# A change to a kernel

A Trainium2 kernel in raw Bass. Each change is traced through the code before it is run; then its result is given, and at the end why.

## The inputs

From the reference program:

~~~python
D_MODEL = 1024
BATCH = 1
SEQ = 1024
DEPTH = 1
DEC_BATCH = 8
DEC_SEQ = 1
PAST_LEN = 4096
PAGE_SIZE = 128
N_GROUPS = 4
W_GRP = D_MODEL // N_GROUPS
HEAD_DIM = 64
H_A = W_GRP // HEAD_DIM
H_C = W_GRP // HEAD_DIM
H_M = 4
HEAD_DIM_M = W_GRP // H_M
G_B = 4
GB_DIM = W_GRP // G_B
CHUNK = 128
QBLK = 128
C_PAIRS = ((128, 1), (512, 4), (2048, 16))
C_WIN = 2048
N_MEM = 256
N_BUCKETS = 32
MAX_DIST = 2048
CONV_W = 3
D_FF = ((8 * D_MODEL // 3 + 127) // 128) * 128
FORGET_BIAS_MEAN = 2.0
EPS = 1e-6
NEG = -1e30
PROJ_WIDTHS = (W_GRP, W_GRP, W_GRP, H_A, W_GRP, W_GRP, W_GRP, W_GRP, W_GRP, W_GRP)
D_IN = sum(PROJ_WIDTHS)
kernel_name = 'hybrid_fox_sgu_dilated_mem_decoder_step'
_drawn_inputs = setup_inputs
def setup_inputs(seed: int = 0) -> dict:
    key = jax.random.key(seed)
    ks = iter(jax.random.split(key, 40))
    def nrm(shape, scale=1.0):
        return scale * jax.random.normal(next(ks), shape, jnp.float32)
    n_pages = PAST_LEN // PAGE_SIZE
    n_used = DEC_BATCH * n_pages
    n_pool = n_used + (n_used + 3) // 4
    cw = min(C_WIN, PAST_LEN)
    page_table = jax.random.permutation(next(ks), n_pool)[:n_used].reshape(DEC_BATCH, n_pages).astype(jnp.int32)
    return {
        'x_prompt': nrm((BATCH, SEQ, D_MODEL)),
        'x_sample': nrm((DEC_BATCH, DEC_SEQ, D_MODEL)),
        'mem_prompt': nrm((BATCH, N_MEM, D_MODEL)),
        'cache_a_k': nrm((DEPTH, n_pool, PAGE_SIZE, H_A, HEAD_DIM)),
        'cache_a_v': nrm((DEPTH, n_pool, PAGE_SIZE, H_A, HEAD_DIM)),
        'cache_a_logf': jax.nn.log_sigmoid(FORGET_BIAS_MEAN + nrm((DEPTH, n_pool, PAGE_SIZE, H_A))),
        'cache_c_k': nrm((DEPTH, DEC_BATCH, cw, H_C, HEAD_DIM)),
        'cache_c_v': nrm((DEPTH, DEC_BATCH, cw, H_C, HEAD_DIM)),
        'cache_mem_k': nrm((DEPTH, DEC_BATCH, N_MEM, H_M, HEAD_DIM_M)),
        'cache_mem_v': nrm((DEPTH, DEC_BATCH, N_MEM, H_M, HEAD_DIM_M)),
        'state_ffn_conv': nrm((DEPTH, DEC_BATCH, CONV_W - 1, 2 * D_FF)),
        'page_table': page_table,
        'norm_mix': 1.0 + nrm((DEPTH, D_MODEL), 0.02),
        'w_in': nrm((DEPTH, D_MODEL, D_IN), D_MODEL ** -0.5),
        'b_forget': FORGET_BIAS_MEAN + nrm((DEPTH, H_A), 0.5),
        'qk_gain': 1.0 + nrm((DEPTH, 6, HEAD_DIM), 0.02),
        'w_spatial': nrm((DEPTH, G_B, CHUNK, CHUNK), CHUNK ** -0.5),
        'b_spatial': 1.0 + nrm((DEPTH, G_B, CHUNK), 0.1),
        'rel_bias': nrm((N_BUCKETS, H_C), 0.1),
        'norm_mem': 1.0 + nrm((DEPTH, D_MODEL), 0.02),
        'w_mem_kv': nrm((DEPTH, D_MODEL, 2 * W_GRP), D_MODEL ** -0.5),
        'norm_out': 1.0 + nrm((DEPTH, D_MODEL), 0.02),
        'w_out': nrm((DEPTH, D_MODEL, D_MODEL), D_MODEL ** -0.5),
        'norm_ffn': 1.0 + nrm((DEPTH, D_MODEL), 0.02),
        'w_up': nrm((DEPTH, D_MODEL, 2 * D_FF), D_MODEL ** -0.5),
        'conv_w': nrm((DEPTH, CONV_W, 2 * D_FF), CONV_W ** -0.5),
        'conv_b': nrm((DEPTH, 2 * D_FF), 0.02),
        'w_down': nrm((DEPTH, D_FF, D_MODEL), D_FF ** -0.5),
    }
def setup_inputs(seed=0):
    import zlib
    import numpy as np
    out = dict(_drawn_inputs(seed))
    spreads = {}
    factors = {'norm_mix': 2.825,
     'norm_mem': 2.837,
     'norm_out': 3.573,
     'norm_ffn': 2.936,
     'conv_b': 5.106}
    for name, (base, spread) in spreads.items():
        noise = np.random.default_rng([zlib.crc32(name.encode()), seed]).standard_normal(out[name].shape)
        drawn = base * np.exp(spread * noise) if base else spread * noise
        out[name] = jnp.asarray(drawn.astype(out[name].dtype))
    for name, factor in factors.items():
        out[name] = (out[name] * factor).astype(out[name].dtype)
    return out
~~~

## The kernel

This version passes the check below. Parts that the changes do not touch are left out, as marked.

~~~python
import math
import numpy as np
import concourse.bass as bass
from concourse import mybir
from concourse.alu_op_type import AluOpType as ALU
from contextlib import ExitStack
P = 128
DM, SEQ, NSAMP, NMEM = 1024, 1024, 8, 256
COLS = NSAMP + SEQ
KC = DM // P
NT = SEQ // P
WG, HD, NH = 256, 64, 4
DFF = 2816
FT = DFF // P
NGRP = FT // 2
PAGES, PSZ, NPOOL = 32, 128, 320
# ... lines 17 to 19 left out
CH = 344
NR = 2 * SEQ - 1 + P - SEQ
BLK = [(0, 512), (512, 260), (772, 512), (1284, 512), (1796, 512)]
ATT, DIL, MEMG = 0, 1, 2
# ... lines 24 to 72 left out
def build(nc, t):
# ... lines 74 to 78 left out
    with ctx:
        base = (nc.sbuf_base + 31) // 32 * 32
        end = 229344
        cur = [base]
        def at(name, shape, dt=f32, off=None):
            size = int(np.prod(shape[1:])) * 4
            size = (size + 31) // 32 * 32
            o = cur[0] if off is None else off
            if off is None:
                cur[0] += size
            assert o + size <= end, (name, o + size - end)
            return nc.alloc_sbuf_tensor_at(name, list(shape), dt, offset=o), o + size
# ... lines 91 to 95 left out
        rstd_off = cur[0]
# ... lines 97 to 107 left out
        cend = cur[0]
        sbase, o = at("sbase", [P, 2 * FT, NSAMP], f32, cfree + 4160)
        assert o <= cend, (o, cend)
        hhi = keep("hhi", [P, KC, COLS], f32r)
        hoff = cur[0] - KC * COLS * 4
        hlo = keep("hlo", [P, KC, COLS], f32r)
# ... lines 114 to 123 left out
        R = cur[0]
# ... lines 125 to 182 left out
        HC = 258
        H2 = 2 * HC
        Q = R
        x2off = end - KC * COLS * 4
        x2 = at("x2", [P, KC, COLS], f32, x2off)[0]
        XP = {0: 0, 3: 1, 4: 2, 1: 3, 5: 4, 6: 5, 2: 6, 7: 7}
# ... lines 189 to 191 left out
        wohi, o5 = at("wohi", [P, 2, KC, P], f32r, att0 + 256); wolo, o5 = at("wolo", [P, 2, KC, P], f32r, o5)
# ... lines 193 to 195 left out
        b11h, o6 = at("b11h", [P, 4, H2], f32r, Q); b11l, o6 = at("b11l", [P, 4, H2], f32r, o6)
        t1h, o6 = at("t1h", [P, 4, H2], f32r, o6); t1l, o6 = at("t1l", [P, 4, H2], f32r, o6)
        b21h, o6 = at("b21h", [P, 4, H2], f32r, o6); b21l, o6 = at("b21l", [P, 4, H2], f32r, o6)
        set0 = o6
# ... lines 200 to 203 left out
        hlr = at("hlr", [P, KC, COLS], f32, hoff + KC * COLS * 4)[0]
        conv0 = o6
        ua, o6 = at("ua", [P, COLS], f32, o6); ug, o6 = at("ug", [P, COLS], f32, o6)
        va, o6 = at("va", [P, COLS], f32, o6); vg, o6 = at("vg", [P, COLS], f32, o6)
        set1 = o6
        uph[1], o6 = at("uph1", [P, 7, 512], f32r, o6); upl[1], o6 = at("upl1", [P, 7, 512], f32r, o6)
        upr.append(at("upr1", [P, 7, 512], f32, o6 - 14336)[0])
        spare = o6
        assert set0 >= o5 and spare + 8192 <= end
        sqx, o5 = at("sqx", [P, COLS], f32, conv0); sacc, o5 = at("sacc", [P, COLS], f32, o5)
        onesf, o5 = at("onesf", [P, P], f32, o5)
        hgl = at("hgl", [P, COLS + H2], f32, set1 - 6208)[0]
        wost1b, o5 = at("wost1b", [P, KC, P], f32, set1 - 6208 + 576)
        assert o5 <= set1
        stT, o5 = at("stT", [P, 2 * FT, 2, NSAMP], f32, set1 + 544)
        assert o5 <= x2off
        p1c, o5 = at("p1c", [P, H2], f32, cfree); u2c, o5 = at("u2c", [P, H2], f32, o5)
        assert o5 <= cfree + 4160
# ... lines 222 to 244 stand in the diff
            return ca[0:rows, a:b]
        def pv(name, rows=P):
            a, b = PR[name]
# ... lines 248 to 262 left out
        scr_x2 = dram("scr_x2", (KC, P, COLS))
        scr_act = dram("scr_act", (FT, P, COLS))
        scr_rs = dram("scr_rs", (COLS,))
        sems = {}
        def S(name):
            if name not in sems:
                sems[name] = ctx.enter_context(nc.semaphore(name))
            return sems[name]
# ... lines 271 to 278 left out
        WID = [w for _, w in BLK] + [512]
        NORM = {0: (0, 8, 0), 3: (0, 8, 2), 4: (256, 4, 4), 5: (0, 4, 5)}
        COPY = {1: (0, 256), 4: (0, 256), 5: (256, 256)}
# ... lines 282 to 292 left out
        def xwhere(i):
            c0, w = ((516, NMEM), (0, 516), (516, 516))[i // 8]
# ... lines 295 to 297 left out
        TOK = [(t["mem"][0:P], P, 9), (t["mem"][P:2 * P], P, 10), (t["x_sample"], NSAMP, 0)] + \
# ... lines 299 to 301 left out
        def xtotal(i):
            return 16 * (i // 7 + 1)
# ... lines 304 to 340 left out
        NKA = NSAMP * PAGES // 4
# ... lines 342 to 345 left out
        def load_pages(sp, pool, seq, group, slot, pages=range(4), dst=ring, sem="ring_ld"):
# ... lines 347 to 361 left out
        NCM = len(cm)
        def cm_load(sp, dst, i, sem, key):
            g, c, b0 = cm[i]
            if g == DIL:
                src = ck_rows(t["cache_c_" + key], c, b0)
                n = CROWS[c]
            else:
                src = t["cache_mem_" + key][0, b0:b0 + 4, c * P:(c + 1) * P].rearrange("b r h e -> r b (h e)")
# ... lines 370 to 375 left out
        VCOL = [slice(0, HD + 1), slice(HD + 1, 2 * HD + 2)]
        DORD = [4, 5, 6, 7, 0, 1, 2, 3]
        S3_, S1_, S2_, S4_, A11_, A12_, A22_ = range(7)
        PROD = [("P1", 0)]
        for p in range(FT):
            PROD += [("P5", p), ("P6", p), ("P2", p), ("P7", p)] + ([("P1", p + 1)] if p + 1 < FT else []) \
                + [("P4", p), ("P3", p)]
        p_no = {x: n + 1 for n, x in enumerate(PROD)}
        NPROD = len(PROD)
# ... lines 385 to 394 stand in the diff
        OCOL = {ATT: 0, DIL: WG, MEMG: 3 * WG}
        ALTERNATE = [7, 0, 6, 1, 5, 2, 4, 3]
        ALTERNATE_0 = [6, 0, 7, 1, 5, 2, 4, 3]
# ... lines 398 to 401 left out
        def prep_piece(H, s):
            if H + 1 >= len(HEADS):
                return None
            return (PREP_TWO if two(H + 1) else PREP_MEM).get(s)
# ... lines 406 to 420 left out
        NVA = NSAMP * PAGES // 4
# ... lines 422 to 434 left out
        for k_ in range(32, NVA):
            v_step[k_] = max(v_step[k_], M0 + 6)
        V_AT = {}
        for k_, g_ in enumerate(v_step):
            V_AT.setdefault(g_, []).append(k_)
        def v_total(k):
# ... lines 441 to 446 stand in the diff
                SET_END[v_step[k_]] = SET_END.get(v_step[k_], []) + [(vset(k_)[0], k_)]
        K_STEP = {1 + 2 * i: NKP + i for i in range(NKA - NKP)}
        GMAX = [(0, 0, 16, 7, 256), (0, 16, 32, 1, 0), (1, 0, 32, 1, 0), (2, 0, 32, 1, 0)]
        TURN_MAX = {3: 0, 33: 1, 46: 2, 57: 3}
        SEND_MAX = {4: 0, 34: 1, 47: 2, 59: 3}
        CMK_AT = {33 + 2 * i + (2 if i >= 6 else 0): i for i in range(NCM)}
        block = ctx.enter_context(nc.Block())
        @block.sync
        def _(sp):
            sp.dma_start(prm_a[:, :], t["prm"][:, 0:PR["gain"][1]]).then_inc(S("prm_ld"), 16)
            def w_load(q):
                b, kc = divmod(q, KC)
                b -= 1
                src = t["w_in"][0, kc * P:(kc + 1) * P, BLK[b][0]:BLK[b][0] + WID[b]] if b >= 0 else \
# ... lines 461 to 464 left out
            def x_load(i):
                c, w, kc, _ = xwhere(i)
# ... lines 467 to 481 left out
            def tok_load(i):
                src, n, _ = TOK[i]
# ... lines 484 to 676 left out
            upL, dnL = t["w_upL"], t["w_down"]
# ... lines 678 to 680 left out
            def raw(p, slot):
# ... lines 682 to 699 left out
            for d in range(KC):
                x2_store(d)
                if d == KC - 1:
                    sp.wait_ge(S("mv_lo"), 12)
                    sums_load(1)
                    plain_load(1)
                if 4 <= d + 3 < KC:
                    sp.wait_ge(S("wo_split"), d + 2)
                    sp.dma_start(wost(d + 3)[:, :, :], t["w_outL"][DORD[d + 3]]).then_inc(S(f"wgt_ld{(d + 3) % 2}"), 16)
# ... lines 709 to 712 left out
            sp.dma_start(rstd_bc[:, :], bass.AP(scr_rs.tensor, scr_rs.offset, [[0, P], [1, COLS]])).then_inc(S("mid_ld"), 16)
            def act_store(p):
                sp.wait_ge(S("gated"), p + 1)
# ... lines 716 to 774 stand in the diff
            def wait(self, name, c):
                if c > self.cur.get(name, 0):
# ... lines 777 to 780 left out
        def wait_zo_free(e, k):
            n = prompt_no[k]
            if n >= 4:
# ... lines 784 to 786 left out
                done = sum(n_out[x[0]] for x in prompt_no if prompt_no[x] % 4 == n % 4 and prompt_no[x] < n and x[0] != 2)
# ... lines 788 to 790 left out
        def OBANK(x, r):
            b0 = (0, 2, 6, 0, 3, 6, 3, 6, 6)[x]
            v = ps[:, b0:b0 + 2, 0:4 * r]
            return v.rearrange("p b (k c) -> p b k c", k=4)
        def ocols(buf, x):
            tt = XT[x]
            c0, r = (0, NSAMP) if tt == "S" else (NSAMP + tt * P, P)
            return buf[:, :, c0:c0 + r].rearrange("p (b k) c -> p b k c", b=2)
        OPART = (slice(0, NSAMP + 3 * P), slice(NSAMP + 3 * P, NSAMP + 6 * P), slice(NSAMP + 6 * P, COLS))
        def U3(par):
            return ps[:, 3 * par:3 * par + 3, 0:CH]
        def c3(ap):
            return ap.rearrange("p (b c) -> p b c", b=3)
        @block.tensor
        def _(pe):
# ... lines 806 to 1151 left out
            def seven(name, p, slot, lhs, rhs, first, before=None):
                for i in range(4):
# ... lines 1154 to 1156 left out
                    for ch in range(2):
                        out = ps[:, 2 * slot + ch, 0:HC]
                        cs = slice(ch * HC, (ch + 1) * HC)
                        hi_, lo_ = uph[p % 2][:, lhs, i * P:(i + 1) * P], upl[p % 2][:, lhs, i * P:(i + 1) * P]
# ... lines 1161 to 1167 left out
            T1 = lambda i: (t1h[:, i, :], t1l[:, i, :])
            V = lambda i: (hhi[:, i, half1], hlo[:, i, half1])
            T3 = lambda i: (hhi[:, i, half2], hlo[:, i, half2])
            B22 = lambda i: (hhi[:, 4 + i, half1], hlo[:, 4 + i, half1])
            T4 = lambda i: (hhi[:, 4 + i, half2], hlo[:, 4 + i, half2])
# ... lines 1173 to 1180 left out
            for p in range(FT):
# ... lines 1182 to 1191 left out
                else:
                    pe.wait_ge(S("x2_add"), KC)
                seven("P2", p, slotW[p], A12_, B21, True, (14, 14, 14, 15) if f0 else None)
                if f0:
                    pe.wait_ge(S("stat"), KC)
                    for c in range(KC + 1):
                        a = slice(c, c + KC * (P - 1) + 1, KC) if c < KC else slice(COLS - P, COLS)
                        m = pe.matmul(ps[:, 6, c:c + 1], sacc[:, a], onesf[:, 0:1], start=True, stop=True)
                    m.then_inc(S("ms_pe"), 1)
                pe.wait_ge(S("copied"), 3 * p + 2)
                seven("P7", p, slotX[p], S3_, T3, False)
                if p + 1 < FT:
                    p1(p + 1)
                pe.wait_ge(S("copied"), 3 * p + 3)
# ... lines 1206 to 1242 stand in the diff
                w = WAT[q // KC]
                act.wait_ge(S(f"stage_ld{q % 4}"), 16 * (q // 4 + 1))
                if q >= NW:
                    act.wait_ge(S("w_used"), q - NW + 1)
                act.activation(whi[:, wslot(q), 0:w], wst[:, q % 4, 0:w], ACT.Copy).then_inc(S("w_hi"), 1)
            def x_hi(i):
                act.wait_ge(xsem(i), xtotal(i))
# ... lines 1250 to 1252 left out
                act.activation(hhi[:, kc, c], xslot(i), ACT.Copy, scale=gain[:, g, kc:kc + 1]).then_inc(S("x_hi"), 1)
            def tok_square(i):
                _, n, c = TOK[i]
# ... lines 1256 to 1524 left out
            def x_high(dst, src):
                act.activation(dst, src, ACT.Copy).then_inc(S("mv_hi"), 1)
# ... lines 1527 to 1620 left out
            def affine_g(p):
                act.wait_ge(S("c_sum"), 5 * p + 3)
# ... lines 1623 to 1626 left out
            def affine_a(p):
                act.wait_ge(S("c_sum"), 5 * p + 5)
                if p:
                    act.wait_ge(S("act_st"), 16 * p)
                tails(ua, p)
                affine(va, ua, p)
# ... lines 1633 to 1687 stand in the diff
            def link(ins):
                chain[0] += 1
                ins.then_inc(S("dve_chain"), 1)
# ... lines 1691 to 2083 left out
                link(dve.tensor_tensor(by_head(prod8[:, 1, :]), by_head(prod8[:, 1, :]), bc(pv("b0", 8)), ALU.add))
# ... lines 2085 to 2228 left out
            def c2(ap):
                return ap.rearrange("p (b c) -> p b c", b=2)
# ... lines 2231 to 2258 left out
            def x_low(dst, src, hi_, high=None):
                lows[0] += 1
                dve.wait_ge(S("mv_hi"), high or lows[0])
                dve.tensor_tensor(dst, src, hi_.bitcast(f32), ALU.subtract).then_inc(S("mv_lo"), 1)
# ... lines 2263 to 2282 left out
                dve.tensor_tensor(raw(S4_), raw(A12_), raw(S2_), ALU.subtract).then_inc(S("s_vec"), 1)
# ... lines 2284 to 2286 left out
                dve.tensor_tensor(upl[p % 2][:, a:b, :], upr[p % 2][:, a:b, :], uph[p % 2][:, a:b, :].bitcast(f32), ALU.subtract).then_inc(S("st_lo"), 1)
# ... lines 2288 to 2356 left out
                dve.tensor_tensor(c2(ua[:, half1]), slot2(slotW[p]), c2(p1c[:, :]), ALU.add).then_inc(S("c_sum"), 1)
            def c22(p):
                dve.wait_ge(S("copied"), 3 * p + 3)
                dve.tensor_tensor(c2(ug[:, half2]), slot2(slotY[p]), c2(ug[:, half2]), ALU.add).then_inc(S("c_sum"), 1)
# ... lines 2361 to 2370 left out
            def c12(p):
                dve.wait_ge(S("p_done"), p_no["P3", p])
                dve.wait_ge(S("copied"), 3 * p + 2)
                dve.tensor_tensor(c2(ua[:, half2]), slot2(slotY[p]), c2(u2c[:, :]), ALU.add).then_inc(S("c_sum"), 1)
                dve.wait_ge(S("c_sum"), 5 * p + 4)
                dve.tensor_tensor(ua[:, :], ua[:, :], rstd_bc[:, :], ALU.mult).then_inc(S("c_sum"), 1)
            def sample(p, u, v, ft, n):
                dve.scalar_tensor_tensor(out=v[:, 0:NSAMP], in0=u[:, 0:NSAMP], scalar=conv[:, 2, ft:ft + 1],
                                         in1=sbase[:, ft, :], op0=ALU.mult, op1=ALU.add).then_inc(S("tap"), 1)
            def taps(p, u, v, ft, n):
                dve.wait_ge(S("aff"), 2 * p + n)
                dve.scalar_tensor_tensor(out=v[:, NSAMP + 1:COLS], in0=u[:, NSAMP:COLS - 1], scalar=conv[:, 1, ft:ft + 1],
                                         in1=v[:, NSAMP + 1:COLS], op0=ALU.mult, op1=ALU.add).then_inc(S("tap"), 1)
                dve.wait_ge(S("tap"), 6 * p + 1 + 2 * n)
                dve.scalar_tensor_tensor(out=v[:, NSAMP + 2:COLS], in0=u[:, NSAMP:COLS - 2], scalar=conv[:, 0, ft:ft + 1],
                                         in1=v[:, NSAMP + 2:COLS], op0=ALU.mult, op1=ALU.add).then_inc(S("tap"), 1)
            def gated(p):
# ... lines 2388 to 2400 stand in the diff
                    dve.wait_ge(S("act_st"), 16 * p)
                sample(p, ua, va, p, 2)
            def sample_g(p):
                dve.wait_ge(S("c_sum"), 5 * p + 3)
                sample(p, ug, vg, FT + p, 1)
            for c in range(FT):
                more = c + 1 < FT
                if c:
                    c12(c - 1)
# ... lines 2410 to 2423 stand in the diff
                if c:
                    gated(c - 1)
                else:
                    dve.wait_ge(S("ms_cp"), 1)
                    dve.reciprocal(rstd_bc[:, 0:KC + 1], rstd_bc[:, 0:KC + 1]).then_inc(S("stat"), 1)
# ... lines 2429 to 2478 stand in the diff
            chain = [1]
            def inverse_rms(out, src, width, done, value):
                r = src.shape[0]
                n = src.shape[1]
                pool.tensor_scalar(out, src, 1.0 / width, EPS, ALU.mult, ALU.add).then_inc(S("pool_chain"), 1)
                chain[0] += 1
                pool.wait_ge(S("pool_chain"), chain[0])
                pool.tensor_tensor(out, out, nhalf[0:r, 0:n], ALU.pow).then_inc(S(done), 1)
# ... lines 2487 to 2551 left out
            def add_sums(p):
                raw = upr[p % 2]
                pool.wait_ge(S("s_raw"), 16 * (p + 1))
                pool.wait_ge(S("w_raw"), 48 * (p + 1))
                if p == 1:
                    pool.wait_ge(S("mv_lo"), 18)
                pool.tensor_tensor(raw[:, S1_, :], raw[:, S3_, :], raw[:, A22_, :], ALU.add).then_inc(S("s_sum"), 1)
                pool.wait_ge(S("s_sum"), 2 * p + 1)
# ... lines 2560 to 2574 stand in the diff
           conv_w, conv_b, w_down):
    import concourse.bacc as bacc
    from concourse.bass_utils import run_bass_kernel_spmd as run
# ... lines 2578 to 2627 left out
~~~

## The check

Each version is built for the chip and then run in the instruction-level simulator with its race detector on. The run must end, and the outputs must be finite and agree with the reference within bounds. A version can fail by a data race, a semaphore race, a deadlock, NaN or inf, wrong values, a read of memory that it has not written, or a refusal by the build. The simulator fills memory that was never written with NaN and refuses most reads of bytes that still belong to an earlier tile.

## Change 1, to the kernel above

~~~diff
--- before.py
+++ after.py
@@ -222,23 +222,33 @@
         t4b = [at(f"t4b{i}", [P, H2], f32, (cfree, cfree + 2080, u10_0 + 4096)[i])[0] for i in range(3)]
         def wost(d):
             return wost0 if d % 2 == 0 else wost1 if d == 1 else wost1b
-        fh = []
-        for n, o5 in ((0, Q), (1, Q + 8256), (2, set0), (3, set0 + 8256), (4, Q + 16512), (5, Q + 24768), (6, Q + 33024),
-                      (7, Q + 41280), (12, set1), (13, set1 + 8256), (14, set1 + 16512), (19, conv0), (20, conv0 + 8256),
-                      (21, base)):
-            h_, o6 = at(f"fh{n}", [P, COLS], f32r, o5)
-            fh.append((n, h_[:, :], at(f"fl{n}", [P, COLS], f32r, o6)[0][:, :], at(f"fr{n}", [P, COLS], f32, o6)[0][:, :]))
-        fh = {n: (h_, l_, r_) for n, h_, l_, r_ in fh}
-        for j in range(KC):
-            fh[8 + j if j < 4 else 11 + j] = (hhi[:, j, :], hlo[:, j, :], hlr[:, j, :])
-        dst2 = [spare, set0 + 16512]
-        dnh, dnl, dnr = [], [], []
-        for n in range(2):
-            h_, o6 = at(f"dnh{n}", [P, 1024], f32r, dst2[n])
-            dnh.append(h_)
-            dnl.append(at(f"dnl{n}", [P, 1024], f32r, o6)[0])
-            dnr.append(at(f"dnr{n}", [P, 1024], f32, o6)[0])
-        yst = at("yst", [P, COLS], f32, base + 8256)[0]
+        HK = FT // 2
+        A0, A1, A2, A3 = hoff, hoff + 4 * 4128, hoff + KC * COLS * 4, hoff + KC * COLS * 4 + 4 * 4128
+        act_off = [Q + 4128 * i for i in range(4)] + [Q + 33024 + 4128 * i for i in range(4)] + \
+            [A0 + 4128 * i for i in range(4)] + [A2 + 4128 * i for i in range(4)] + [A3 + 4128 * i for i in range(4)] + \
+            [A1, A1 + 4128]
+        act_t = [at(f"act{f}", [P, COLS], f32, act_off[f])[0] for f in range(FT)]
+        wa_off = [Q + 16512 + 2048 * k for k in range(8)] + [set1 + 11 * 2048 + 2048 * i for i in range(3)]
+        w_a = [at(f"wa{k}", [P, 512], f32, wa_off[k])[0] for k in range(HK)]
+        w_b = [at(f"wb{k}", [P, 512], f32, set1 + 2048 * k)[0] for k in range(HK)]
+        bh, bl, wh, wl, wr = [], [], [], [], []
+        for n, o5 in enumerate((set0, set0 + 8256, set0 + 16512, spare)):
+            h_, o6 = at(f"bh{n}", [P, H2], f32r, o5)
+            bh.append(h_)
+            h_, o6 = at(f"bl{n}", [P, H2], f32r, o6)
+            bl.append(h_)
+            h_, o6 = at(f"wh{n}", [P, 512], f32r, o6)
+            wh.append(h_)
+            wr.append(at(f"wr{n}", [P, 512], f32, o6)[0])
+            h_, o6 = at(f"wl{n}", [P, 512], f32r, o6)
+            wl.append(h_)
+        xq0, o6 = at("xq0", [P, 4, H2], f32, A1 + 2 * 4128)
+        assert o6 == A2
+        xq1, o6 = at("xq1", [P, 4, H2], f32, conv0)
+        xq2, o6 = at("xq2", [P, 4, H2], f32, o6)
+        assert o6 == set1
+        u_p1, o6 = at("u_p1", [P, 4, H2], f32, rstd_off)
+        assert o6 <= cend
         ps = ctx.enter_context(nc.psum_tensor("ps", [P, 8, 512], f32))
         def cv(name, rows=P):
             a, b = CA[name]
@@ -385,10 +395,46 @@
         slotX, slotY, slotW, slotF = [0], [1], [2], [3]
         for p in range(FT):
             slotX.append(slotF[p]); slotY.append(slotW[p]); slotW.append(slotX[p]); slotF.append(slotY[p])
-        GRAN = [((0, 1), f, f + 4) for f in (0, 4, 8, 12)] + [((d,), 16, FT) for d in (0, 1)] \
-            + [((d,), a, b) for d in range(2, KC) for a, b in ((0, 8), (8, 15), (15, FT))]
-        NG = len(GRAN)
-        g_end = {d: max(n for n in range(NG) if d in GRAN[n][0]) for d in range(KC)}
+        PHASE = ["P1", "P2", "P6", "P7", "P4", "P5", "P3"]
+        NSTEP = len(PHASE) * HK
+        def step_of(phase, k):
+            return PHASE.index(phase) * HK + k
+        def col_half(c):
+            return slice(0, H2) if c == 0 else slice(H2, COLS)
+        def operand(st):
+            ph, k = PHASE[st // HK], st % HK
+            f = k if ph in ("P1", "P6", "P7", "P5") else HK + k
+            return act_t[f][:, col_half(1 if ph in ("P7", "P3") else 0)]
+        def weight(st):
+            ph, k = PHASE[st // HK], st % HK
+            return (w_a[k] if ph in ("P1", "P7") else w_b[k] if ph == "P5" else wr[st % 4])[:, :]
+        RING_NO = {}
+        for ph_ in ("P1", "P2", "P6", "P4", "P3"):
+            for k_ in range(HK):
+                RING_NO[step_of(ph_, k_)] = len(RING_NO)
+        POOL_NO = {}
+        for name_ in ("T3", "T2"):
+            for k_ in range(HK):
+                POOL_NO[name_, k_] = 2 * FT + 2 * k_ + (1 if name_ == "T3" else 2)
+        for name_ in ("x12", "x22"):
+            POOL_NO[name_] = 2 * FT + 2 * HK + (1 if name_ == "x12" else 2)
+        for k_ in range(HK):
+            POOL_NO["T4", k_] = POOL_NO["x22"] + k_ + 1
+        POOL_NO["x21"] = POOL_NO["T4", HK - 1] + 1
+        for k_ in range(HK):
+            POOL_NO["T1", k_] = POOL_NO["x21"] + k_ + 1
+            POOL_NO["S1", k_] = POOL_NO["x21"] + HK + k_ + 1
+        VEC_NO = {}
+        for k_ in range(HK):
+            VEC_NO["S3", k_] = 2 * FT + 2 * k_ + 1
+            VEC_NO["S2", k_] = 2 * FT + 2 * k_ + 2
+            VEC_NO["S2b", k_] = 2 * FT + 2 * HK + k_ + 1
+            VEC_NO["S4", k_] = 2 * FT + 3 * HK + k_ + 1
+        MV0, ST0 = 21, 3 * FT
+        EVICT = ["P2", "P6", "P7", "P4", "P5", "P3"]
+        def xq(mi, ni):
+            return scr_x2[4 * mi:4 * mi + 4, :, col_half(ni)].rearrange("d p c -> p d c")
+        OUT_AT = {"P2": (xq0, 0, 0), "P6": (xq1, 0, 1), "P7": (xq2, 1, 1), "P4": (xq0, 1, 0), "P5": (xq2, 1, 1), "P3": (xq1, 0, 1)}
         XT = [7, 6, 5, 4, 3, 2, 1, 0, "S"]
         SX = {0: 0, 2: 1, 3: 2, 1: 3}
         qdil = oN[:, :, WG:2 * WG]
@@ -441,6 +487,18 @@
             return 16 * (k // 4 + 1)
         def k_total(n):
             return 64 * (n // 4 + 1) if n < NKA else 64 * (NKA // 4) + 16 * ((n - NKA) // 4 + 1)
+        NWL = NKA + NCM
+        def ring_total(n):
+            s4 = n % 4
+            return k_total(max(m for m in range(NWL) if m % 4 == s4)) + 16 * (n // 4 + 1)
+        H2_ORDER = [f for k_ in range(HK) for f in ((k_, HK + k_) if k_ >= 4 else (HK + k_,))]
+        def h2_total(i):
+            s4 = i % 4
+            return xtotal(max(m for m in range(3 * KC) if m % 7 == s4)) + 16 * (i // 4 + 1)
+        def wb_total(k):
+            return 16 * len(range(k % 4, 3 + NT, 4)) + 16 * (k // 4 + 1)
+        def act_total(f):
+            return 16 * (12 + f // 4 + 1)
         SET_END = {}
         for k_ in range(NV):
             if vset(k_)[2]:
@@ -716,59 +774,114 @@
                 if p:
                     sp.wait_ge(S("act_st"), 16 * p)
                 sp.dma_start(scr_act[p], va[:, :]).then_inc(S("act_st"), 16)
-            def down_load(n):
-                dd, fa_, fb_ = GRAN[n]
-                w = len(dd) * P
-                if n >= 2:
-                    sp.wait_ge(S("p_done"), NPROD + n - 1)
-                src = dnL[fa_:fb_, :, dd[0] * P:dd[0] * P + w].rearrange("f p c -> p f c")
-                dst = dnr[n % 2][:, 0:(fb_ - fa_) * w].rearrange("p (f c) -> p f c", c=w)
-                sp.dma_start(dst, src).then_inc(S(f"wgt_ld{n % 2}"), 16)
-            def act_loads(done, p, fs):
-                sp.wait_ge(S("p_done"), p_no[done, p])
-                for f in fs:
-                    sp.wait_ge(S("act_st"), 16 * (f + 1))
-                    if f >= 4:
-                        sp.wait_ge(S(f"stage_ld{f % 4}"), 16 * (12 + f // 4))
-                    sp.dma_start(fh[f][2], scr_act[f]).then_inc(S(f"stage_ld{f % 4}"), 16)
+            def act_load(f, full=False):
+                sp.wait_ge(S("act_st"), 16 * (f + 1))
+                if f >= 4:
+                    sp.wait_ge(S(f"stage_ld{f % 4}"), act_total(f - 4))
+                c = slice(0, COLS if full else H2)
+                sp.dma_start(act_t[f][:, c], scr_act[f, :, c]).then_inc(S(f"stage_ld{f % 4}"), 16)
+            def act_load2(f):
+                i = H2_ORDER.index(f)
+                if i >= 4:
+                    sp.wait_ge(S(f"x_ld{i % 4}"), h2_total(i - 4))
+                if i == 0:
+                    sp.wait_ge(S("act_st"), 16 * (FT - 1))
+                if f == FT - 1:
+                    sp.wait_ge(S("act_st"), 16 * FT)
+                sp.dma_start(act_t[f][:, col_half(1)], scr_act[f, :, col_half(1)]).then_inc(S(f"x_ld{i % 4}"), 16)
+            def down_w(mi, f):
+                return dnL[f, :, 512 * mi:512 * mi + 512]
+            def wa_load(k):
+                if k >= 4:
+                    sp.wait_ge(S(f"ring_ld{k % 4}"), ring_total(k - 4))
+                sp.dma_start(w_a[k][:, :], down_w(0, k)).then_inc(S(f"ring_ld{k % 4}"), 16)
+            def wb_load(k):
+                if k >= 4:
+                    sp.wait_ge(S(f"tok_ld{k % 4}"), wb_total(k - 4))
+                sp.dma_start(w_b[k][:, :], down_w(1, k)).then_inc(S(f"tok_ld{k % 4}"), 16)
+            def ring_load(st):
+                ph, k = PHASE[st // HK], st % HK
+                mi = 1 if ph in ("P6", "P4") else 0
+                n = RING_NO[st]
+                sp.wait_ge(S("p_done"), NPROD + st - 3)
+                sp.dma_start(wr[st % 4][:, :], down_w(mi, HK + k)).then_inc(S(f"ring_ld{n % 4}"), 16)
+            def x_quarter(i, dst, mi, ni):
+                if i:
+                    sp.wait_ge(S("y_ld"), 16 * i)
+                sp.dma_start(dst[:, :, :], xq(mi, ni)).then_inc(S("y_ld"), 16)
+            def y_store(ph, j):
+                buf, mi, ni = OUT_AT[ph]
+                sp.wait_ge(S("x2_add"), KC + 4 * EVICT.index(ph) + j + 1)
+                sp.dma_start(t["o_yT"][:, 4 * mi + j, col_half(ni)], buf[:, j, :]).then_inc(S("y_out"), 16)
             for c in range(FT):
                 if c + 2 < FT:
                     sp.wait_ge(S("p_done"), p_no["P7", c])
                     sums_load(c + 2)
                 if c == 1:
                     sp.wait_ge(S("x2_st"), 16 * KC)
-                    down_load(0)
                 if c:
                     act_store(c - 1)
                 if c + 2 < FT:
                     sp.wait_ge(S("p_done"), p_no["P4", c])
                     plain_load(c + 2)
                 if c == FT - 2:
-                    act_loads("P1", FT - 1, (0, 1))
-                    sp.wait_ge(S("p_done"), p_no["P3", c])
-                    down_load(1)
-                    act_loads("P3", c, (2, 3))
-                    act_loads("P5", FT - 1, (4, 5))
-            act_loads("P2", FT - 1, (6, 7))
-            act_loads("P7", FT - 1, (8, 9, 10, 11))
-            act_loads("P3", FT - 1, range(12, 17))
-            down_load(2)
-            act_loads("P3", FT - 1, (17, 18))
+                    sp.wait_ge(S("p_done"), p_no["P1", FT - 1])
+                    for f in range(4):
+                        act_load(f, True)
+                    sp.wait_ge(S("p_done"), p_no["P5", FT - 1])
+                    for k in range(8):
+                        wa_load(k)
+            sp.wait_ge(S("p_done"), p_no["P2", FT - 1])
+            for f in range(4, 8):
+                act_load(f)
+            sp.wait_ge(S("p_done"), p_no["P7", FT - 1])
+            for f in range(8, 16):
+                act_load(f)
+            sp.wait_ge(S("p_done"), p_no["P3", FT - 1])
+            for k in range(8, HK):
+                wa_load(k)
+            for f in range(16, 21):
+                act_load(f)
+            x_quarter(0, xq0, 0, 0)
             act_store(FT - 1)
-            sp.wait_ge(S("act_st"), 16 * FT)
-            act_loads("P3", FT - 1, (19, 20))
             sp.wait_ge(S("aff"), 2 * FT)
             sp.dma_start(t["o_u10"], u10[:, :, :]).then_inc(S("out"), 16)
+            for f in H2_ORDER[0:8]:
+                act_load2(f)
+            sp.wait_ge(S("act_st"), 16 * FT)
+            act_load(21)
+            for f in H2_ORDER[8:]:
+                act_load2(f)
+            for st in range(HK, NSTEP):
+                ph, k = PHASE[st // HK], st % HK
+                if st in RING_NO:
+                    ring_load(st)
+                if ph == "P2":
+                    if k == 1:
+                        x_quarter(1, xq1, 0, 1)
+                    if k == 3:
+                        x_quarter(2, xq2, 1, 1)
+                    wb_load(k)
+                if st == step_of("P6", 3):
+                    for j in range(4):
+                        y_store("P2", j)
+                if st == step_of("P6", 6):
+                    sp.wait_ge(S("y_out"), 16 * 4)
+                    x_quarter(3, xq0, 1, 0)
+                if st == step_of("P5", 0):
+                    for j in range(4):
+                        y_store("P4", j)
+                if st == step_of("P3", 3):
+                    for j in range(4):
+                        y_store("P5", j)
+            for j in range(3):
+                y_store("P3", j)
+            for ch in range(2):
+                sp.wait_ge(S("x2_add"), KC + 24 + ch)
+                c0 = H2 + ch * HC
+                sp.dma_start(t["o_yT"][:, 3, c0:c0 + HC], xq1[:, 3, ch * HC:(ch + 1) * HC]).then_inc(S("y_out"), 16)
             sp.wait_ge(S("out"), 48)
-            act_loads("P3", FT - 1, (21,))
-            for n in range(3, NG):
-                down_load(n)
-            for ch in range(3):
-                sp.wait_ge(S("x2_add"), 2 * KC + ch)
-                cs = slice(ch * CH, (ch + 1) * CH)
-                sp.dma_start(t["o_yT"][:, KC - 1, cs], yst[:, cs]).then_inc(S("out"), 16)
-            sp.wait_ge(S("out"), 16 * (3 + 3))
-            sp.wait_ge(S("y_out"), 16 * (KC - 1))
+            sp.wait_ge(S("y_out"), 16 * 17)
         class PassTargets:
             def __init__(self, eng):
                 self.eng, self.cur = eng, {}
@@ -1206,37 +1319,34 @@
                 seven("P4", p, slotX[p], A22_, T4, False, (11, 16, 19, 21) if f0 else None)
                 pe.wait_ge(S("c_sum"), 5 * p + 2)
                 seven("P3", p, slotY[p], S4_, B22, False)
-            def down(n, d, f, chs, first, last):
-                dd, fa_, fb_ = GRAN[n]
-                w = len(dd) * P
-                c = (f - fa_) * w + (d - dd[0]) * P
-                hi_, lo_ = dnh[n % 2][:, c:c + P], dnl[n % 2][:, c:c + P]
-                a_hi, a_lo, _ = fh[f]
-                for ch in chs:
-                    out, cs = ps[:, 3 * (d % 2) + ch, 0:CH], slice(ch * CH, (ch + 1) * CH)
-                    pe.matmul(out, hi_, a_hi[:, cs], start=first, stop=False)
-                    pe.matmul(out, hi_, a_lo[:, cs], start=False, stop=False)
-                    m = pe.matmul(out, lo_, a_hi[:, cs], start=False, stop=last)
-                return m
-            pe.wait_ge(S("c_sum"), 5 * (FT - 1) + 1)
-            for n, (dd, fa_, fb_) in enumerate(GRAN):
-                pe.wait_ge(S("st_lo"), 3 * FT + n + 1)
-                if dd[0] >= 2 and fa_ == 0:
-                    pe.wait_ge(S("x2_add"), KC + dd[0] - 1)
-                if n < NG - 1:
-                    for f in range(fa_, fb_):
-                        if n < 5:
-                            pe.wait_ge(S("mv_lo"), 21 + f + 1)
-                        for d in dd:
-                            if n == 0 and f == 0 and d == 1:
-                                pe.wait_ge(S("c_sum"), 5 * (FT - 1) + 4)
-                            m = down(n, d, f, range(3), f == 0, f == FT - 1)
-                    m.then_inc(S("p_done"), 1)
-                else:
-                    for ch in range(3):
-                        for f in range(fa_, fb_):
-                            m = down(n, KC - 1, f, (ch,), False, f == FT - 1)
-                        m.then_inc(S("p_done"), 1)
+            bank_of = [slotF[FT - 1], slotW[FT - 1], slotX[FT - 1], slotY[FT - 1]]
+            def bank_free(ph, j):
+                if ph == "P1":
+                    pe.wait_ge(S("c_sum"), 5 * (FT - 1) + (-1, 1, 3, 4)[j])
+                    return
+                if ph == "P2":
+                    pe.wait_ge(S("copied"), 3 * FT + j + 1)
+                    return
+                pe.wait_ge(S("x2_add"), KC + 4 * (PHASE.index(ph) - 2) + j + 1)
+            FRESH = ("P1", "P6", "P5")
+            for st in range(NSTEP):
+                ph, k = PHASE[st // HK], st % HK
+                n = st % 4
+                pe.wait_ge(S("mv_lo"), MV0 + st + 1)
+                pe.wait_ge(S("st_lo"), ST0 + st + 1)
+                fresh = ph in FRESH
+                for j in range(4):
+                    if k == 0:
+                        bank_free(ph, j)
+                    hi_, lo_ = wh[n][:, j * P:(j + 1) * P], wl[n][:, j * P:(j + 1) * P]
+                    for ch in range(2):
+                        out, cs = ps[:, 2 * bank_of[j] + ch, 0:HC], slice(ch * HC, (ch + 1) * HC)
+                        pe.matmul(out, hi_, bh[n][:, cs], start=(fresh and k == 0), stop=False, skip_group_check=not fresh)
+                        pe.matmul(out, hi_, bl[n][:, cs], start=False, stop=False, skip_group_check=not fresh)
+                        m = pe.matmul(out, lo_, bh[n][:, cs], start=False, stop=(k == HK - 1), skip_group_check=not fresh)
+                        if k == HK - 1 and (j < 3 and ch == 1 or j == 3 and ch == 0 and st == NSTEP - 1):
+                            m.then_inc(S("pair_done"), 1)
+                m.then_inc(S("p_done"), 1)
         @block.scalar
         def _(act):
             def split_hi(q):
@@ -1633,55 +1743,71 @@
             def silu(p):
                 act.wait_ge(S("tap"), 6 * p + 4)
                 act.activation(vg[:, :], vg[:, :], ACT.Silu).then_inc(S("silu"), 1)
-            def act_hi(f):
-                act.wait_ge(S(f"stage_ld{f % 4}"), 16 * (12 + f // 4 + 1))
-                x_high(fh[f][0], fh[f][2])
-            def down_hi(n):
-                dd, fa_, fb_ = GRAN[n]
-                w = (fb_ - fa_) * len(dd) * P
-                act.wait_ge(S(f"wgt_ld{n % 2}"), 16 * (4 + n // 2 + 1))
-                act.activation(dnh[n % 2][:, 0:w], dnr[n % 2][:, 0:w], ACT.Copy).then_inc(S("st_hi"), 1)
+            def b_hi(st):
+                ph, k = PHASE[st // HK], st % HK
+                if st < 3:
+                    act.wait_ge(S("p_done"), p_no["P3", FT - 2])
+                elif st > 3:
+                    act.wait_ge(S("p_done"), NPROD + st - 3)
+                if ph in ("P1", "P2"):
+                    f = k + (HK if ph == "P2" else 0)
+                    act.wait_ge(S(f"stage_ld{f % 4}"), act_total(f))
+                elif ph != "P7" and ph != "P3":
+                    act.wait_ge(S("s_sum"), POOL_NO[{"P6": "T2", "P4": "T4", "P5": "T1"}[ph], k])
+                act.activation(bh[st % 4][:, :], operand(st), ACT.Copy).then_inc(S("mv_hi"), 1)
+            def w_hi(st):
+                ph, k = PHASE[st // HK], st % HK
+                if ph in ("P1", "P2", "P4"):
+                    n = RING_NO[st]
+                    act.wait_ge(S(f"ring_ld{n % 4}"), ring_total(n))
+                elif ph in ("P6", "P3"):
+                    act.wait_ge(S("s_vec"), VEC_NO["S2" if ph == "P6" else "S4", k])
+                elif ph == "P5":
+                    act.wait_ge(S("s_sum"), POOL_NO["S1", k])
+                act.activation(wh[st % 4][:, :], weight(st), ACT.Copy).then_inc(S("st_hi"), 1)
+            def p1_copy(j):
+                act.wait_ge(S("pair_done"), j + 1) if j < 3 else act.wait_ge(S("p_done"), NPROD + HK)
+                b0 = 2 * (slotF, slotW, slotX, slotY)[j][FT - 1]
+                act.activation(u_p1[:, j, :].rearrange("p (b c) -> p b c", b=2), ps[:, b0:b0 + 2, 0:HC], ACT.Copy)\
+                    .then_inc(S("copied"), 1)
             for c in range(FT):
                 more = c + 1 < FT
                 if c:
                     if more:
                         w_plain(c + 1)
                     else:
-                        down_hi(0)
-                        act_hi(0)
+                        b_hi(0)
                     affine_a(c - 1)
                     if more:
                         w_sums(c + 1)
                     else:
-                        act_hi(1)
+                        b_hi(1)
                     u2_copy(c)
                     if more:
                         w_vec(c + 1)
+                    else:
+                        w_hi(0)
+                        w_hi(1)
                     silu(c - 1)
+                    if not more:
+                        b_hi(2)
+                        w_hi(2)
                     u3_copy(c)
                 if more:
                     act.wait_ge(S("p_done"), p_no["P1", c + 1])
                     act.wait_ge(S("c_sum"), 5 * c + 1)
                     copy_out(p1c[:, :], slotX[c + 1])
-                else:
-                    act_hi(2)
-                    act_hi(3)
                 affine_g(c)
-            down_hi(1)
-            act_hi(4)
+            b_hi(3)
+            w_hi(3)
             affine_a(FT - 1)
-            act_hi(5)
             silu(FT - 1)
-            for f in (6, 7, 8, 9):
-                act_hi(f)
-            down_hi(2)
-            for f in (10, 11, 12, 13):
-                act_hi(f)
-            down_hi(3)
-            for f in range(14, FT):
-                act_hi(f)
-            for n in range(4, NG):
-                down_hi(n)
+            for st in range(4, NSTEP):
+                b_hi(st)
+                w_hi(st)
+                if st == HK + 2:
+                    for j in range(4):
+                        p1_copy(j)
         @block.vector
         def _(dve):
             chain = [0]
@@ -2388,13 +2514,54 @@
                 dve.wait_ge(S("silu"), p + 1)
                 dve.wait_ge(S("tap"), 6 * p + 6)
                 dve.tensor_tensor(va[:, :], va[:, :], vg[:, :], ALU.mult).then_inc(S("gated"), 1)
-            def down_low(n):
-                dd, fa_, fb_ = GRAN[n]
-                w = (fb_ - fa_) * len(dd) * P
-                dve.wait_ge(S("st_hi"), 3 * FT + n + 1)
-                dve.tensor_tensor(dnl[n % 2][:, 0:w], dnr[n % 2][:, 0:w], dnh[n % 2][:, 0:w].bitcast(f32), ALU.subtract).then_inc(S("st_lo"), 1)
-            def act_low(f):
-                x_low(fh[f][1], fh[f][2], fh[f][0])
+            def b_lo(st):
+                dve.wait_ge(S("mv_hi"), MV0 + st + 1)
+                dve.tensor_tensor(bl[st % 4][:, :], operand(st), bh[st % 4][:, :].bitcast(f32), ALU.subtract).then_inc(S("mv_lo"), 1)
+            def w_lo(st):
+                ph, k = PHASE[st // HK], st % HK
+                if ph == "P4":
+                    dve.wait_ge(S("s_sum"), POOL_NO["S1", k])
+                    dve.wait_ge(S("s_vec"), VEC_NO["S2b", k])
+                dve.wait_ge(S("st_hi"), ST0 + st + 1)
+                dve.tensor_tensor(wl[st % 4][:, :], weight(st), wh[st % 4][:, :].bitcast(f32), ALU.subtract).then_inc(S("st_lo"), 1)
+            def w_sum(st):
+                ph, k = PHASE[st // HK], st % HK
+                n = RING_NO.get(st)
+                raw = wr[st % 4][:, :]
+                if ph == "P6":
+                    dve.wait_ge(S(f"tok_ld{k % 4}"), wb_total(k))
+                    dve.tensor_tensor(w_a[k][:, :], w_a[k][:, :], w_b[k][:, :], ALU.subtract).then_inc(S("s_vec"), 1)
+                    dve.wait_ge(S(f"ring_ld{n % 4}"), ring_total(n))
+                    dve.wait_ge(S("s_vec"), VEC_NO["S3", k])
+                    dve.tensor_tensor(raw, raw, w_a[k][:, :], ALU.subtract).then_inc(S("s_vec"), 1)
+                if ph == "P4":
+                    dve.wait_ge(S(f"ring_ld{n % 4}"), ring_total(n))
+                    dve.tensor_tensor(w_a[k][:, :], raw, w_a[k][:, :], ALU.subtract).then_inc(S("s_vec"), 1)
+                if ph == "P3":
+                    dve.wait_ge(S(f"ring_ld{n % 4}"), ring_total(n))
+                    dve.wait_ge(S("s_vec"), VEC_NO["S2b", k])
+                    dve.tensor_tensor(raw, raw, w_a[k][:, :], ALU.subtract).then_inc(S("s_vec"), 1)
+            def evict(ph, j):
+                e = EVICT.index(ph)
+                end = (PHASE.index(ph) + 1) * HK
+                dve.wait_ge(S("pair_done"), 3 * (e + 1) + j + 1) if j < 3 else dve.wait_ge(S("p_done"), NPROD + end)
+                buf = OUT_AT[ph][0]
+                if j == 0:
+                    if ph == "P2":
+                        dve.wait_ge(S("y_ld"), 16)
+                    elif ph != "P5" and ph != "P3":
+                        dve.wait_ge(S("s_sum"), POOL_NO[{"P6": "x12", "P7": "x22", "P4": "x21"}[ph]])
+                b0 = 2 * (slotF, slotW, slotX, slotY)[j][FT - 1]
+                if ph == "P3" and j == 3:
+                    dve.wait_ge(S("pair_done"), 3 * 7 + 1)
+                    for ch in range(2):
+                        if ch == 1:
+                            dve.wait_ge(S("p_done"), NPROD + end)
+                        q = buf[:, j, ch * HC:(ch + 1) * HC]
+                        dve.tensor_tensor(q, ps[:, b0 + ch, 0:HC], q, ALU.add).then_inc(S("x2_add"), 1)
+                    return
+                q = c2(buf[:, j, :])
+                dve.tensor_tensor(q, ps[:, b0:b0 + 2, 0:HC], q, ALU.add).then_inc(S("x2_add"), 1)
             def sample_a(p):
                 dve.wait_ge(S("c_sum"), 5 * p + 5)
                 if p:
@@ -2410,14 +2577,12 @@
                     sample_a(c - 1)
                 if more:
                     w_vector(c + 1)
-                else:
-                    down_low(0)
                 if c:
                     taps(c - 1, ug, vg, FT + c - 1, 1)
                 if more:
                     w_low(c + 1, 1, A11_, A22_ + 1)
                 else:
-                    act_low(0)
+                    b_lo(0)
                 if c:
                     taps(c - 1, ua, va, c - 1, 2)
                 c11(c)
@@ -2429,50 +2594,39 @@
                 if more:
                     w_low(c + 1, 2, S3_, S1_ + 1)
                 else:
-                    act_low(1)
+                    b_lo(1)
                 c22(c)
                 if c:
                     c22_scale(c)
                 if more:
                     w_low(c + 1, 3, S2_, S4_ + 1)
                 else:
-                    act_low(2)
-                    act_low(3)
+                    w_lo(0)
+                    w_lo(1)
+                    b_lo(2)
+                    w_lo(2)
                 if c == 0:
                     c22_scale(c)
                 c21(c)
                 sample_g(c)
             c12(FT - 1)
             sample_a(FT - 1)
-            down_low(1)
+            b_lo(3)
+            w_lo(3)
             taps(FT - 1, ug, vg, 2 * FT - 1, 1)
-            act_low(4)
             taps(FT - 1, ua, va, FT - 1, 2)
-            act_low(5)
             gated(FT - 1)
-            for f in (6, 7, 8, 9):
-                act_low(f)
-            down_low(2)
-            for f in (10, 11, 12, 13):
-                act_low(f)
-            down_low(3)
-            for f in range(14, FT):
-                act_low(f)
-            def add_y(d):
-                dve.wait_ge(S("p_done"), NPROD + g_end[d] + 1)
-                dve.wait_ge(S("y_ld"), 16 * (d + 1))
-                dve.tensor_tensor(c3(yst[:, :]), U3(d % 2), c3(yst[:, :]), ALU.add).then_inc(S("x2_add"), 1)
-            for n in range(4, NG):
-                down_low(n)
-                for d in range(KC - 1):
-                    if g_end[d] == n - 2:
-                        add_y(d)
-            for ch in range(3):
-                dve.wait_ge(S("p_done"), NPROD + NG + ch)
-                if ch == 0:
-                    dve.wait_ge(S("y_ld"), 16 * KC)
-                cs = slice(ch * CH, (ch + 1) * CH)
-                dve.tensor_tensor(yst[:, cs], ps[:, 3 + ch, 0:CH], yst[:, cs], ALU.add).then_inc(S("x2_add"), 1)
+            for st in range(4, NSTEP):
+                if st + 1 < NSTEP:
+                    w_sum(st + 1)
+                b_lo(st)
+                w_lo(st)
+                ph = PHASE[(st - 3) // HK]
+                if (st - 3) % HK == HK - 1 and ph in EVICT:
+                    for j in range(4):
+                        evict(ph, j)
+            for j in range(4):
+                evict("P3", j)
         @block.gpsimd
         def _(pool):
             pool.memset(nhalf[:, :], -0.5).then_inc(S("pool_chain"), 1)
@@ -2560,15 +2714,39 @@
                 pool.tensor_tensor(raw[:, S3_, :], raw[:, S3_, :], raw[:, A11_, :], ALU.add).then_inc(S("s_sum"), 1)
             for p in range(FT):
                 add_sums(p)
-            for d in range(KC):
-                if d:
-                    pool.wait_ge(S("x2_add"), KC + d)
-                    pool.dma_start(t["o_yT"][:, d - 1, :], yst[:, :]).then_inc(S("y_out"), 16)
-                    pool.wait_ge(S("y_out"), 16 * d)
+            def summed(out, a, b, op):
+                pool.tensor_tensor(out, a, b, op).then_inc(S("s_sum"), 1)
+            for k in range(HK):
+                top, bottom = act_t[k], act_t[HK + k]
+                if k >= 4:
+                    i = H2_ORDER.index(k)
+                    pool.wait_ge(S(f"x_ld{i % 4}"), h2_total(i))
                 else:
-                    pool.wait_ge(S("x2_st"), 16 * KC)
-                    pool.wait_ge(S("out"), 48)
-                pool.dma_start(yst[:, :], scr_x2[d]).then_inc(S("y_ld"), 16)
+                    pool.wait_ge(S(f"stage_ld{k % 4}"), act_total(k))
+                i = H2_ORDER.index(HK + k)
+                pool.wait_ge(S(f"x_ld{i % 4}"), h2_total(i))
+                summed(top[:, col_half(1)], bottom[:, col_half(1)], top[:, col_half(1)], ALU.subtract)
+                pool.wait_ge(S("mv_lo"), MV0 + step_of("P1", k) + 1)
+                pool.wait_ge(S("s_sum"), POOL_NO["T3", k])
+                summed(top[:, col_half(0)], top[:, col_half(0)], top[:, col_half(1)], ALU.add)
+            for name, i, buf in (("x12", 2, xq1), ("x22", 3, xq2)):
+                pool.wait_ge(S("y_ld"), 16 * i)
+                pool.wait_ge(S("copied"), 3 * FT + 4)
+                summed(buf[:, :, :], buf[:, :, :], u_p1[:, :, :], ALU.add)
+            for k in range(HK):
+                pool.wait_ge(S("mv_lo"), MV0 + step_of("P2", k) + 1)
+                summed(act_t[HK + k][:, col_half(0)], act_t[HK + k][:, col_half(0)], act_t[k][:, col_half(0)], ALU.subtract)
+            pool.wait_ge(S("y_ld"), 64)
+            summed(xq0[:, :, :], xq0[:, :, :], u_p1[:, :, :], ALU.add)
+            for k in range(HK):
+                pool.wait_ge(S("mv_lo"), MV0 + step_of("P6", k) + 1)
+                pool.wait_ge(S("s_sum"), POOL_NO["T4", k])
+                summed(act_t[k][:, col_half(0)], act_t[HK + k][:, col_half(1)], act_t[k][:, col_half(0)], ALU.subtract)
+            for k in range(HK):
+                n = RING_NO[step_of("P4", k)]
+                pool.wait_ge(S(f"ring_ld{n % 4}"), ring_total(n))
+                pool.wait_ge(S("s_vec"), VEC_NO["S3", k])
+                summed(w_b[k][:, :], w_b[k][:, :], wr[step_of("P4", k) % 4][:, :], ALU.add)
 def kernel(x_prompt, x_sample, mem_prompt, cache_a_k, cache_a_v, cache_a_logf, cache_c_k, cache_c_v,
            cache_mem_k, cache_mem_v, state_ffn_conv, page_table, norm_mix, w_in, b_forget, qk_gain,
            w_spatial, b_spatial, rel_bias, norm_mem, w_mem_kv, norm_out, w_out, norm_ffn, w_up,
~~~

### Trace

1. Hunks, in order.
 - Allocation: `fh`, `dnh/dnl/dnr` and `yst` go. `act_t`, `w_a`, `w_b`, four slots `bh/bl/wh/wl/wr`, `xq0..2` and `u_p1` come.
 - Tables: seven phases of HK=11 steps (77), with counts `POOL_NO` (s_sum), `VEC_NO` (s_vec) and `RING_NO` (ring_ld).
 - Totals for the reused ring_ld, x_ld, tok_ld and stage_ld.
 - sync: new loads and stores; the `out` 48 wait moves to the end.
 - tensor: 77 steps, PSUM slots F, W, X, Y, new `pair_done`.
 - scalar: `b_hi`, `w_hi`, `p1_copy`.
 - vector: `b_lo`, `w_lo`, `w_sum`, `evict`.
 - gpsimd: T3, T2, x12, x22, T4, x21, T1 and S1 replace the yst DMAs.

2. Space. Does slot 0 run into slot 1? bh and bl take 2064 bytes, rounded to 2080, ending at 4160. wh ends at 6208. `wr.append(at(...)[0])` does not advance `o6`, so wl lies on wr and ends at 8256, exactly slot 1's start. Three slots use 24768 of the 28672 bytes from set0 to conv0. Slot 3 needs spare+8256, while the printed assert covers spare+8192. R is not printed, so the last 64 bytes cannot be decided. xq1+xq2 = 16512 = set1-conv0, and xq0 ends at A2. Both asserts hold.

3. Lifetimes of reused bytes. act 0-3 lie on b11 and wait for P1 of pass 21. w_a 0-7 lie on t1 after P5. act 4-7 lie on b21 after P2. act 8-15 lie on hhi/hlo 0-3 after P7. The rest wait for P3. Slots 0-2 wait for `p_no["P3", FT - 2]`, the last even pass. Slot 3 may cover x2, but `affine_a(20)` waited on act_st, whose first store followed the `x2_st` wait. xq1/xq2 over ua..vg load after act_st reaches 16*22, past gated(21). u10's place is left out, so its overlap with u_p1 cannot be decided.

4. Algebra. With A the weights: S3=A11-A21, S2=A22-S3, S1=A21+A22, S4=A12-S2. T3=B22-B12, T2=B11+T3, T1=B22-T2=B12-B11. T4 is coded as B21-T2, the opposite sign, and P4 is added in PSUM, so C21=U3-P4 comes out. Without `start`, P2 builds on P1, P7 and P4 build on P6, and P3 builds on P5. P1 re-enters through x12, x22 and x21. C22 takes P7's eviction and then P5's; C12 takes P6's and then P5+P3. All four quarters are right.

5. PSUM. Is a bank rewritten while it is read? P1 waits c_sum 104, 106, 108, 109; slotF[21]=slotY[20], read by c12(20), whose add is 5*20+4=104. P2 waits copied 67..70. P6 waits x2_add KC+1.., P2's evictions, and P3 waits KC+16+j+1, P5's. The final split eviction waits pair_done 22 for bank half 0 while PE writes the other bank. Each pair is held.

6. Ring slots. `ring_load(st)` waits NPROD+st-3, i.e. step st-4 finished. st=11 uses wr[3] after step 7. In P4, wl would destroy the raw tile that S1 and S2b read; `w_lo` waits for `POOL_NO["S1", k]` and `VEC_NO["S2b", k]`. w_a[0] is rewritten at st=43, after P7's step 33 used it.

7. Deadlock. At st=24 DVE's `w_sum(25)` needs ring 25, which sync issues before blocking in y_store P2. At st=68, `w_sum(69)` needs p_done NPROD+66, step 65, the last of P5, and then P5 is evicted so that PE step 66 can start. p1_copy after st=13 needs only ring 13, gated on step 9. x21 needs y_ld 64, after y_out 64, after P2's evictions. Every wait advances.

8. Counts. s_sum starts at 44. T3/T2 take 45..66, x12 67, x22 68, T4 69..79, x21 80, T1 81..91, S1 92..102, matching issue order. y_out: 4+4+4+3+2=17. x2_add ends at KC+25. H2_ORDER has 4+14=18 entries, and each load on a semaphore waits for the one four back.

9. Pool against itself. T2 reads T3, with `pool.wait_ge(S("s_sum"), POOL_NO["T3", k])` between. T4 of k reads `act_t[k][:, col_half(0)]`, which T2 of k wrote. Who waits for that T2? The highest s_sum wait on the Pool queue before the T4 loop is T3 of k=10, value 65. T2 of k≤9 ends at 64 or less and is covered. T2 of k=10 is number 66, and nothing on the queue has waited for it.

10. Does another wait carry 66? T4 of k=10 waits mv_lo 21+21+1=43, b_lo(21). That follows b_hi(21), a P2 step, which waits on p_done and stage_ld only. The first consumer of 66 is b_hi(32). x12 and x22 wait on y_ld and copied, whose chains (sync loads; p1_copy after st=13) hold no s_sum. So no semaphore orders T2 of k=10 before T4 of k=10.

11. Does that matter? The Trainium skill's GPSIMD page says consecutive Pool instructions are no barrier between cores, while each core takes its own 16 partitions of every instruction. Both operations are elementwise on the same partitions, so bytes would be right on silicon. This code nevertheless puts a same-engine wait at other such hazards: T3 to T2, T4 to T1, S3 to S2, add_sums. Thirteen instructions lie from T2 to T4 at k=10, counting T4 itself, so values are unlikely to suffer; a detector that orders by semaphores would object.

12. Remaining same-engine cases. T1 waits T4 of k, which also covers T2. Evictions into xq1 and xq2 are ordered through PE's x2_add waits. `w_lo` in P6 follows S2 through w_hi.

13. Operands. DVE adds one PSUM and one SBUF input; Pool touches SBUF only; f32r tiles are written by ACT or DVE.

14. Weighing. Values, counts and progress trace clean. The one open link is T2 to T4 at k=10, and a race report there is the likeliest failure. If the detector accepts Pool's in-order same-partition execution, the version should pass. The undecided bytes of slot 3 and the place of u10 are smaller risks.

Verdict before the run: it fails with a data race (chance of passing: 50 in 100).

### Result

The version failed with a data race.

~~~text
RaceCondition: Single-core race (core 0)
READ(act10_171) without proper synchronization with prior op WRITE(act10_171) which is Pool instruction #230, but this READ is only synchronized with Pool instructions through #229.
Prior Instruction I-21171 :  PL TensorTensor wait:S[s_sum]>=65 out=[dt.float32@act10_171_set:[[1032, 128], [1, 516]]] in=[dt.float32@act10_171_set:[[1032, 128], [1, 516]], dt.float32@act10_171_set+516:[[1032, 128], [1, 516]]] op=AluOpType.add  update:S[s_sum]++1
Current Instruction I-21199 :  PL TensorTensor wait:S[mv_lo]>=43 out=[dt.float32@act21_182_set:[[1032, 128], [1, 516]]] in=[dt.float32@act21_182_set:[[1032, 128], [1, 516]], dt.float32@act10_171_set:[[1032, 128], [1, 516]]] op=AluOpType.subtract  update:S[s_sum]++1
~~~

## Trying a fix

Steps 9 and 10 found this fault. Pool instruction #230 is T2 of k=10, count 66, writing `act10`. The read is T4 of k=10, waiting `mv_lo` 43. Coverage through #229 is T3, count 65. T4 needs a wait for `POOL_NO["T2", k]`.

~~~diff
--- before.py
+++ after.py
@@ -2736,4 +2736,5 @@
             for k in range(HK):
                 pool.wait_ge(S("mv_lo"), MV0 + step_of("P2", k) + 1)
+                pool.wait_ge(S("s_sum"), POOL_NO["T2", k])
                 summed(act_t[HK + k][:, col_half(0)], act_t[HK + k][:, col_half(0)], act_t[k][:, col_half(0)], ALU.subtract)
             pool.wait_ge(S("y_ld"), 64)
~~~

At k=10 the new wait asks `s_sum` for 66, the count T2 itself supplies, so the read of `act10` follows the write. Every awaited increment is earlier on the Pool queue, so no deadlock arises and no count moves. T1 already waits for T4. The risk is a later fault, in P4, P5, P3 or the last evictions, which the stopped run never reached; their waits trace clean. Chance of passing: 84 in 100.

The patched version passed the check.

The run confirms that `act10` was the only access the check objected to: the steps after it, which the stopped run had not reached, passed. The patched version was not run on a chip. The patch supplies the order that the check asks for; on a chip it likely changes no value, so there it does no more than quiet the check. Ten of its eleven waits, k=0 to 9, are already met through the T3 waits; only the last, at k=10, adds an order.

## Why change 1 failed

The message shows the rule of this check for these two instructions: a read on Pool needs a wait or an explicit drain that covers Pool's own write, and queue order alone does not count. No such pair stood here before the change. Pool's printed sums were those of `add_sums`, with `pool.wait_ge(S("s_sum"), 2 * p + 1)` after the first; the T2 and T4 loops came with the change.

On a chip this is likely the checker's objection only. Both instructions cover 128 partitions from the same start, so each core reads what it wrote itself; the Trainium skill's GPSIMD page puts the stale read where a different core wrote, and has a core start an instruction after finishing its share of the last. Not run.

The trace in hindsight. The verdict before the run was right, and steps 9 and 10 decided it; their numbers recount. Step 2 took the 28672 bytes from set0 to conv0 partly from left-out lines, and left slot 3's last 64 bytes open; step 3 left u10's place open. The version built, and the patched version, which adds one line, keeps both layouts and passed, so neither is a fault for this check. Step 11's count of thirteen instructions from T2 to T4, counting T4 itself, is right; its reading that bytes would be right on silicon stays not run.

To carry over. For this check, when a loop on one engine reads what an earlier loop on that engine wrote, look at the last trip of the earlier loop: waits inside that loop may cover every trip but the last, and a wait on another engine's counter covers it only if the awaited count is itself ordered after the write, directly or through a chain of waits.
